# A change to a kernel

A Trainium2 kernel in Tile for eight cores. Each change is traced through the code before it is run; then its result is given, and at the end why.

## The inputs

From the reference program:

~~~python
D_MODEL = 1024
BATCH = 1
SEQ = 1024
DEPTH = 1
DEC_BATCH = 1
DEC_SEQ = 4096
PAST_LEN = 128
HEAD_DIM = 64
N_HEADS = 8
KV_HEADS = 2
GROUP = N_HEADS // KV_HEADS
D_ATTN = N_HEADS * HEAD_DIM
D_KV = KV_HEADS * HEAD_DIM
D_CONV = D_MODEL // 2
CONV_GROUPS = 8
D_MIX = D_ATTN + D_CONV
WINDOW = 128
BLOCK = 128
KEY_SPAN = BLOCK + 2 * WINDOW
CONV_K = 31
CONV_PAD = (CONV_K - 1) // 2
PROJ_WIDTH = D_ATTN + 2 * D_KV + D_ATTN + 2 * D_CONV + D_CONV
SPLITS = (D_ATTN, D_ATTN + D_KV, D_ATTN + 2 * D_KV, 2 * D_ATTN + 2 * D_KV,
          2 * D_ATTN + 2 * D_KV + 2 * D_CONV)
EPS = 1e-6
NEG = -1e30
kernel_name = "hymba_swa_conformer_encoder"
_drawn_inputs = setup_float32
def setup_float32(seed: int = 0) -> dict:
    key = jax.random.key(0)
    ks = jax.random.split(key, 12)
    f32 = jnp.float32
    x_prompt = jax.random.normal(ks[0], (BATCH, SEQ, D_MODEL), f32)
    x_sample = jax.random.normal(ks[1], (DEC_BATCH, DEC_SEQ, D_MODEL), f32)
    norm_g = 1.0 + 0.02 * jax.random.normal(ks[2], (DEPTH, D_MODEL), f32)
    w_in = jax.random.normal(ks[3], (DEPTH, D_MODEL, PROJ_WIDTH), f32) * D_MODEL ** -0.5
    attn_sink = 0.5 * jax.random.normal(ks[4], (DEPTH, N_HEADS), f32)
    dw_w = jax.random.normal(ks[5], (DEPTH, CONV_K, D_CONV), f32) * CONV_K ** -0.5
    dw_b = 0.02 * jax.random.normal(ks[6], (DEPTH, D_CONV), f32)
    conv_ln_g = 1.0 + 0.02 * jax.random.normal(ks[7], (DEPTH, D_CONV), f32)
    conv_ln_b = 0.02 * jax.random.normal(ks[8], (DEPTH, D_CONV), f32)
    w_out = jax.random.normal(ks[9], (DEPTH, D_MIX, D_MODEL), f32) * D_MIX ** -0.5
    final_g = 1.0 + 0.02 * jax.random.normal(ks[10], (D_MODEL,), f32)
    return {"x_prompt": x_prompt, "x_sample": x_sample, "norm_g": norm_g, "w_in": w_in,
            "attn_sink": attn_sink, "dw_w": dw_w, "dw_b": dw_b, "conv_ln_g": conv_ln_g,
            "conv_ln_b": conv_ln_b, "w_out": w_out, "final_g": final_g}
def setup_float32(seed=0):
    import zlib
    import numpy as np
    out = dict(_drawn_inputs(seed))
    spreads = {}
    factors = {'norm_g': 6.787,
     'attn_sink': 8.0,
     'dw_b': 18.662,
     'conv_ln_g': 34.932,
     'conv_ln_b': 35.617,
     'final_g': 8.497}
    for name, (base, spread) in spreads.items():
        noise = np.random.default_rng([zlib.crc32(name.encode()), seed]).standard_normal(out[name].shape)
        drawn = base * np.exp(spread * noise) if base else spread * noise
        out[name] = __import__('jax').numpy.asarray(drawn.astype(out[name].dtype))
    for name, factor in factors.items():
        out[name] = (out[name] * factor).astype(out[name].dtype)
    return out
def setup_inputs():
    return {k: jnp.asarray(v).astype(jnp.bfloat16) for k, v in setup_float32(0).items()}
~~~

## The kernel

This version passes the check below.

~~~python
import numpy as np
from concourse import bass, mybir
from concourse.libnrt import PhysicalAddress
from concourse.replica_groups import get_dma_mask_from_physical, logical_to_physical_core_id
BF = mybir.dt.bfloat16
F32 = mybir.dt.float32
ACT = mybir.ActivationFunctionType
ALU = mybir.AluOpType
D = 1024
NB = 5
T = NB * 128
EPS = 1e-6
SEG = (0, 544)
PADT = 704
GROUPS = [list(range(8))]
def input_shard_spec():
    ax = ("core_a", "core_b", "hbm")
    return {"x_prompt": (None, ax, None), "x_sample": (None, ax, None)}
def _tables():
    q = np.arange(128)[:, None]
    j = np.arange(384)[None, :]
    dist = np.abs(q - j + 128)
    far = np.where(dist <= 128, dist, 1e33).astype(np.float32)
    stack = (np.arange(128)[:, None] % 32 == np.arange(32)[None, :]).astype(np.float32)
    ident = np.eye(128, dtype=np.float32)
    edge = np.zeros((8, 2), np.float32)
    edge[0, 0] = 1e33
    edge[7, 1] = 1e33
    return ident, far, stack, edge
def kernel(tc, ins, outs):
    nc = tc.nc
    V, G, A, PE, SP = nc.vector, nc.gpsimd, nc.scalar, nc.tensor, nc.sync
    ident_np, far_np, stack_np, edge_np = _tables()
    ident_d = nc.inline_tensor(ident_np, "k_ident")
    far_d = nc.inline_tensor(far_np, "k_far")
    stack_d = nc.inline_tensor(stack_np, "k_stack")
    edge_d = nc.inline_tensor(edge_np, "k_edge")
    w_in = ins["w_in"][0]
    w_out_d = ins["w_out"][0]
    pid = nc.partition_id()
    from contextlib import ExitStack
    from itertools import chain, repeat
    with ExitStack() as top:
        a = top.enter_context(tc.sbuf_pool(name="a", bufs=1))
        ov = top.enter_context(tc.sbuf_pool(name="ov", bufs=1))
        wk = top.enter_context(tc.sbuf_pool(name="wk", bufs=2))
        psum = top.enter_context(tc.psum_pool(name="ps", bufs=2))
        top.enter_context(tc.manual_schedule(engines={nc.gpsimd.engine}))
        x = a.tile([128, NB, D], BF, name="x")
        mixT = a.tile([128, 8, T], BF, name="mixT")
        w_out = a.tile([128, 8, D], BF, name="w_out")
        fg = a.tile([128, D], BF, name="fg")
        ident = a.tile([128, 128], BF, name="ident")
        mhalf = a.tile([128, 8], F32, name="mhalf")
        gate = a.tile([128, 8, T], BF, name="gate")
        qT = a.tile([128, 4, T], BF, name="qT")
        kv = a.tile([128, 2, 9, 128], BF, name="kv")
        def over(shape, dt, name, offset):
            return ov.tile(shape, dt, name=name, offset=offset)
        h2 = over([128, 4, PADT], BF, "h2", 97792)
        hT = over([128, 8, T], BF, "hT", 75264)
        identf = over([128, 128], F32, "identf", 74752)
        kvr = over([128, 10, 768], BF, "kvr", 54272)
        her = over([128, 10, 256], BF, "her", 16384)
        dw = over([32, 512], BF, "dw", 72704)
        V.memset(dw[:], 0.0)
        A.dma_start(out=identf[:], in_=ident_d[:, :])
        ng = a.tile([128, 8], BF, name="ng")
        G.dma_start(out=ng[:], in_=ins["norm_g"][0].rearrange("(k p) -> p k", p=128))
        for tb in range(4):
            SP.dma_start(out=x[:, tb, :], in_=ins["x_sample"][0, tb * 128:(tb + 1) * 128, :])
        SP.dma_start(out=x[:, 4, :], in_=ins["x_prompt"][0])
        w = {}
        offs = {"kv": (512, 256, 16384), "u": (1280, 1024, 0), "ga": (768, 512, 37888), "q": (0, 512, 21504),
                "gc": (2304, 512, 46080)}
        for name, (c0, n, off) in offs.items():
            w[name] = over([128, 8, n], BF, "w_" + name, off)
        pieces = [("q", 0, 512, 4), ("u", 512, 512, 2), ("u", 0, 512, 2), ("ga", 0, 512, 4),
                  ("gc", 0, 512, 8)]
        SP.dma_start(out=w["kv"][:], in_=w_in[:, 512:768].rearrange("(k p) n -> p k n", p=128))
        far = over([128, 384], F32, "far", 69632)
        SP.dma_start(out=far[:], in_=far_d[:, :])
        SP.dma_start(out=dw[0:31, :], in_=ins["dw_w"][0])
        prm = a.tile([128, 3, 4], BF, name="prm")
        for i, nm in enumerate(("dw_b", "conv_ln_g", "conv_ln_b")):
            SP.dma_start(out=prm[:, i, :], in_=ins[nm][0].rearrange("(b p) -> p b", p=128))
        sinkb = a.tile([128, 8], BF, name="sinkb")
        SP.dma_start(out=sinkb[:], in_=ins["attn_sink"][0:1, :].broadcast_to([128, 8]))
        stackf = a.tile([128, 32], F32, name="stackf")
        SP.dma_start(out=stackf[:], in_=stack_d[:, :])
        for name, h, m, kk in pieces:
            c0 = offs[name][0]
            for k in range(0, 8, kk):
                SP.dma_start(out=w[name][:, k:k + kk, h:h + m],
                             in_=w_in[k * 128:(k + kk) * 128, c0 + h:c0 + h + m].rearrange("(k p) n -> p k n", p=128))
        SP.dma_start(out=w_out[:], in_=w_out_d.rearrange("(k p) n -> p k n", p=128))
        V.memset(mhalf[:], -0.5)
        for s in (0, 9):
            V.memset(kvr[:, s, :], 0.0)
        V.memset(h2[:, :, 542:544], 0.0)
        V.memset(h2[:, :, 702:704], 0.0)
        he = a.tile([128, 4, 4, 16], BF, name="he")
        V.memset(he[:], 0.0)
        onesm = a.tile([128, 128], BF, name="onesm")
        V.memset(onesm[:], 1.0 / 512)
        ones1 = a.tile([128, 128], BF, name="ones1")
        V.memset(ones1[:], 1.0)
        V.tensor_copy(ident[:], identf[:])
        ident4 = a.tile([128, 128], BF, name="ident4")
        V.tensor_scalar(ident4[:], identf[:], 4.0, None, ALU.mult)
        ngf = a.tile([128, 8], F32, name="ngf")
        V.tensor_copy(ngf[:], ng[:])
        ss = a.tile([128, NB], F32, name="ss")
        rr = a.tile([128, NB], F32, name="rr")
        kp = psum.tile([128, 512], F32, name="kp", tag="s", bufs=3)
        vp = psum.tile([128, 512], F32, name="vp", tag="s", bufs=3)
        kvp = psum.tile([128, 2, 128], F32, name="kvp", tag="s", bufs=3)
        xn, tp = {}, {}
        def square(tb):
            junk = wk.tile([128, D], BF, name="junk", tag="t1")
            A.activation(junk[:], x[:, tb, :], ACT.Square, scale=1.0 / 32, accum_out=ss[:, tb:tb + 1])
            G.tensor_scalar(ss[:, tb:tb + 1], ss[:, tb:tb + 1], EPS, 0.0, ALU.add, ALU.add)
            G.tensor_tensor(rr[:, tb:tb + 1], ss[:, tb:tb + 1], mhalf[:, 0:1], ALU.pow)
        def normed(tb):
            xn[tb] = wk.tile([128, D], BF, name="xn", tag="t2")
            V.tensor_scalar(xn[tb][:], x[:, tb, :], rr[:, tb:tb + 1], None, ALU.mult)
            tp[tb] = psum.tile([128, 8, 128], BF, name="tp", tag="t")
            for k in range(8):
                PE.transpose(tp[tb][:, k, :], xn[tb][:, k * 128:(k + 1) * 128], ident[:])
        def moved(tb):
            tok = slice(tb * 128, (tb + 1) * 128)
            V.tensor_tensor(hT[:, :, tok], tp[tb][:], ngf[:].unsqueeze(2).broadcast_to([128, 8, 128]), ALU.mult)
        def keys(tb):
            tok = slice(tb * 128, (tb + 1) * 128)
            ko = kp[:, tok] if tb < 4 else kvp[:, 0, :]
            vo = vp[:, tok] if tb < 4 else kvp[:, 1, :]
            for k in range(8):
                PE.matmul(ko, w["kv"][:, k, 0:128], hT[:, k, tok], start=k == 0, stop=k == 7)
            for k in range(8):
                PE.matmul(vo, hT[:, k, tok], w["kv"][:, k, 128:256], start=k == 0, stop=k == 7)
        dve_order = ExitStack()
        dve_order.enter_context(tc.manual_schedule(engines={nc.vector.engine}))
        with tc.manual_schedule(engines={nc.tensor.engine}):
            for tb in range(NB):
                square(tb)
            normed(0)
            normed(1)
            for tb in range(NB):
                moved(tb)
                if tb + 2 < NB:
                    normed(tb + 2)
                keys(tb)
        wq2 = over([128, 8, 4, 2, 64], BF, "wq2", 29696)
        for g in range(2):
            V.tensor_copy(wq2[:, :, :, g, :], w["q"][:, :, g * 256:(g + 1) * 256].rearrange("p k (i n) -> p k i n", i=4))
        A.copy(kv[:, 0, 1:5, :].rearrange("p b t -> p (b t)"), kp[:])
        A.copy(kv[:, 1, 1:5, :].rearrange("p b t -> p (b t)"), vp[:])
        A.copy(kv[:, :, 7, :], kvp[:])
        kve = a.tile([128, 2, 3, 128], BF, name="kve")
        for e, s in enumerate((7, 4, 1)):
            V.tensor_copy(kve[:, :, e, :], kv[:, :, s, :])
        edge = a.tile([128, 2], F32, name="edge")
        G.dma_start(out=edge[:], in_=edge_d[bass.ds(pid, 1), :].broadcast_to([128, 2]))
        G.dma_start(out=fg[:], in_=ins["final_g"][None, :].broadcast_to([128, D]))
        bias = [over([128, 8, 384], BF, "bias0", 85504), over([128, 8, 384], BF, "bias1", 91648),
                a.tile([128, 8, 384], BF, name="bias2"), a.tile([128, 8, 384], BF, name="bias3")]
        def build_bias(v):
            fv = far
            if v:
                fv = over([128, 384], F32, "farv%d" % v, 71168)
                G.tensor_copy(fv[:], far[:])
                if v & 1:
                    G.tensor_scalar(fv[:, 0:128], far[:, 0:128], edge[:, 0:1], 0.0, ALU.add, ALU.add)
                if v & 2:
                    G.tensor_scalar(fv[:, 256:384], far[:, 256:384], edge[:, 1:2], 0.0, ALU.add, ALU.add)
            for h in range(8):
                G.tensor_scalar(bias[v][:, h, :], fv[:], -(2.0 ** -(h + 1)), 0.0, ALU.mult, ALU.add)
        build_bias(0)
        with tc.collective(replica_groups=GROUPS, shared_outs=[kvr[:]], sems=1) as cc:
            inc = cc.remote_dma_broadcast_einops(kvr[:, 1:9, :], kve[:].rearrange("p a b c -> p (a b c)"),
                                                 remote_sem=cc.sems[0], repeat="R p f -> S p R f")
            cc.wait_inc(cc.sems[0], inc, acquire=[kvr[:]])
        prmf = a.tile([128, 3, 4], F32, name="prmf")
        hprm = a.tile([128, 3, 4], F32, name="hprm")
        sink = a.tile([128, 8], F32, name="sink")
        nsink = a.tile([128, 8], F32, name="nsink")
        stack = a.tile([128, 32], BF, name="stack")
        wst = a.tile([128, 16, 8], BF, name="wst")
        wc = a.tile([128, 128, 32], BF, name="wc")
        def params():
            V.tensor_copy(prmf[:], prm[:])
            V.tensor_scalar(hprm[:], prm[:], 0.5, None, ALU.mult)
            V.tensor_copy(sink[:], sinkb[:])
            V.tensor_scalar(nsink[:], sinkb[:], -1.0, None, ALU.mult)
            V.tensor_copy(stack[:], stackf[:])
            dwT = over([32, 16, 32], BF, "dwT", 73728)
            V.transpose(dwT[:].rearrange("p a b -> p (a b)"), dw[:])
            for j in range(4):
                V.tensor_scalar(wst[32 * j:32 * j + 32, :, :], dwT[:, :, j::4], 0.5, None, ALU.mult)
        def build_wc():
            G.tensor_tensor(wc[:], stack[:].unsqueeze(1).broadcast_to([128, 128, 32]),
                            wst[:].rearrange("p a k -> p (a k)").unsqueeze(2).broadcast_to([128, 128, 32]), ALU.mult)
        def banks(tags):
            while True:
                yield from tags
        def proj(wt, c0, big, small, late=False):
            for k in range(8):
                lhsT = wt[:, k, c0:c0 + 128]
                PE.matmul(big, lhsT, hT[:, k, 0:512], start=k == 0, stop=k == 7)
                if not late:
                    PE.matmul(small, lhsT, hT[:, k, 512:640], start=k == 0, stop=k == 7)
                yield
            if late:
                for k in range(8):
                    PE.matmul(small, wt[:, k, c0:c0 + 128], hT[:, k, 512:640], start=k == 0, stop=k == 7)
                yield
        BUFS = {"m": 2, "p": 1, "s": 3, "t": 2}
        def bank(tag):
            return psum.tile([128, 512], F32, name="bk_" + tag, tag=tag, bufs=BUFS[tag])
        def gates(nm, tags):
            pp = bank("p")
            o = 0 if nm == "ga" else 4
            for i in range(4):
                pb = bank(next(tags))
                yield from proj(w[nm], i * 128, pb[:], pp[:, i * 128:(i + 1) * 128], i == 0)
                tg = wk.tile([128, 512], BF, name="tg")
                A.activation(tg[:], pb[:], ACT.Tanh, scale=0.5)
                V.scalar_tensor_tensor(gate[:, o + i, 0:512], tg[:], 1.0, pb[:], ALU.add, ALU.mult)
            tg = wk.tile([128, 512], BF, name="tg")
            A.activation(tg[:], pp[:], ACT.Tanh, scale=0.5)
            V.scalar_tensor_tensor(gate[:, o:o + 4, 512:640], tg[:].rearrange("p (i t) -> p i t", i=4), 1.0,
                                   pp[:].rearrange("p (i t) -> p i t", i=4), ALU.add, ALU.mult)
        def drain(gen):
            for _ in gen:
                pass
        params()
        dve_order.close()
        def queries():
            qp = bank("p")
            for i in range(4):
                qb = bank("m")
                yield from proj(wq2[:].rearrange("p k i g n -> p k (i g n)"), i * 128, qb[:], qp[:, i * 128:(i + 1) * 128])
                A.mul(qT[:, i, 0:512], qb[:], 0.125)
            A.mul(qT[:, :, 512:640], qp[:].rearrange("p (i t) -> p i t", i=4), 0.125)
        done, ungated = set(), []
        bias_of = (bias[1], bias[0], bias[0], bias[2], bias[3])
        def attention(tb, fill):
            bt = bias_of[tb]
            fill = iter(fill) if isinstance(fill, tuple) else repeat(fill)
            s0 = tb if tb < 4 else 6
            tok = slice(tb * 128, (tb + 1) * 128)
            nm_ = wk.tile([128, 8], F32, name="nm_")
            sm = wk.tile([128, 8], F32, name="sm")
            av = wk.tile([128, 8, 64], F32, name="av", bufs=1)
            def scores(i):
                ps = []
                for g in range(2):
                    sp_ = psum.tile([128, 384], F32, name="sp_", tag="s", bufs=3)
                    PE.matmul(sp_[:], qT[64 * g:64 * g + 64, i, tok],
                              kv[64 * g:64 * g + 64, 0, s0:s0 + 3, :].rearrange("p a t -> p (a t)"),
                              start=True, stop=True)
                    ps.append(sp_)
                out = []
                for g in range(2):
                    h = 4 * g + i
                    V.tensor_tensor_reduce(ps[g][:], ps[g][:], bt[:, h, :], -1.0, nsink[:, h:h + 1],
                                           ALU.add, ALU.min, nm_[:, h:h + 1])
                    p = wk.tile([128, 384], BF, name="p", bufs=4)
                    A.activation(p[:], ps[g][:], ACT.Exp, bias=nm_[:, h:h + 1], scale=-1.0, accum_out=sm[:, h:h + 1])
                    out.append(p)
                return out
            nxt = scores(0)
            yield next(fill)
            for i in range(4):
                cur = nxt
                if i < 3:
                    nxt = scores(i + 1)
                yield next(fill)
                ptv = psum.tile([128, 512], F32, name="ptv", tag="t", bufs=2)
                pt = ptv[:].bitcast(BF)
                for g in range(2):
                    for kb in range(3):
                        c = (g * 3 + kb) * 128
                        PE.transpose(pt[:, c:c + 128], cur[g][:, kb * 128:(kb + 1) * 128], ident[:])
                pts = wk.tile([128, 2, 3, 128], BF, name="pts")
                (V.tensor_copy if i % 2 else A.copy)(pts[:].rearrange("p g k t -> p (g k t)"), pt[:, 0:768])
                yield next(fill)
                if i == 3:
                    es = wk.tile([128, 8], F32, name="es")
                    V.tensor_tensor(es[:], nm_[:], sink[:], ALU.add)
                    A.activation(es[:], es[:], ACT.Exp)
                    den = wk.tile([128, 8], F32, name="den")
                    V.tensor_tensor(den[:], es[:], sm[:], ALU.add)
                    V.tensor_scalar(den[:], den[:], 0.5, None, ALU.mult)
                    rd = wk.tile([128, 8], F32, name="rd")
                    V.reciprocal(rd[:], den[:])
                for g in range(2):
                    for kb in range(3):
                        PE.matmul(ptv[:, 384 + 64 * g:448 + 64 * g], pts[:, g, kb, :],
                                  kv[:, 1, s0 + kb, 64 * g:64 * g + 64], start=kb == 0, stop=kb == 2)
                A.copy(av[:, i::4, :], ptv[:, 384:512].rearrange("p (g d) -> p g d", g=2))
            ao = wk.tile([128, 8, 64], BF, name="ao")
            V.tensor_tensor(ao[:], av[:], rd[:].unsqueeze(2).broadcast_to([128, 8, 64]), ALU.mult)
            yield 2 * next(fill)
            aoT = psum.tile([128, 4, 128], BF, name="aoT", tag="t", bufs=2)
            for i in range(4):
                PE.transpose(aoT[:, i, :], ao[:].rearrange("p h d -> p (h d)")[:, i * 128:(i + 1) * 128], ident[:])
            if "ga" in done:
                V.tensor_tensor(mixT[:, 0:4, tok], aoT[:], gate[:, 0:4, tok], ALU.mult)
            else:
                V.tensor_copy(mixT[:, 0:4, tok], aoT[:])
                ungated.append(tok)
        hc = over([128, 4, T], BF, "hc", 97792)
        def conv_mm(pb, b, k, src):
            for q in range(4):
                PE.matmul(pb(slice(32 * q, 32 * q + 32)), wc[:, (4 * b + q) * 8 + k, :], src(st[:, b, q, :], 4 * k),
                          start=k == 0, stop=k == 7, tile_position=(0, 32 * q))
        def conv_a():
            for h in range(2):
                pb = bank("m")
                for b in (2 * h, 2 * h + 1):
                    o = b % 2 * 256
                    for k in range(8):
                        conv_mm(lambda r: pb[r, o:o + 256], b, k, lambda s_, c: s_[:, 128 + c:384 + c])
                        yield
                for b in (2 * h, 2 * h + 1):
                    o = b % 2 * 256
                    A.activation(hc[:, b, 0:256], pb[:, o:o + 256], ACT.Identity, bias=prmf[:, 0, b:b + 1])
        def conv_b():
            for b in range(4):
                pb = bank("m")
                for k in range(8):
                    conv_mm(lambda r: pb[r, 0:256].rearrange("p (a t) -> p a t", a=2), b, k,
                            lambda s_, c: s_[:, c:c + 512].rearrange("p (a t) -> p a t", a=4)[:, 0::3, :])
                    yield
                for k in range(8):
                    conv_mm(lambda r: pb[r, 256:384], b, k, lambda s_, c: s_[:, 544 + c:672 + c])
                    if k % 4 == 3:
                        yield
                A.activation(hc[:, b, 256:640], pb[:, 0:384], ACT.Identity, bias=prmf[:, 0, b:b + 1])
        rbs = a.tile([128, T], BF, name="rbs")
        def conv_norm(c0, c1, waits):
            n = c1 - c0
            for _ in range(waits[0]):
                yield
            pn = bank("p")
            for b in range(4):
                PE.matmul(pn[:, 0:n], onesm[:], hc[:, b, c0:c1], start=b == 0, stop=b == 3)
            sq = over([128, 4, n], BF, "sq%d" % c0, 81920)
            for b in range(4):
                V.tensor_tensor(hc[:, b, c0:c1], hc[:, b, c0:c1], pn[:, 0:n], ALU.subtract)
                (A.activation(sq[:, b, :], hc[:, b, c0:c1], ACT.Square) if b % 2 == 0 else
                 G.tensor_tensor(sq[:, b, :], hc[:, b, c0:c1], hc[:, b, c0:c1], ALU.mult))
            for _ in range(waits[1]):
                yield
            nb = n // 128
            for t in range(nb):
                for b in range(4):
                    PE.matmul(pn[:, n + t:n + t + 1], sq[:, b, t * 128:(t + 1) * 128], onesm[:, 0:1],
                              start=b == 0, stop=b == 3)
            ve = wk.tile([128, 8], F32, name="ve")
            V.tensor_scalar(ve[:, 0:nb], pn[:, n:n + nb], EPS, None, ALU.add)
            rs = wk.tile([128, 8], F32, name="rs")
            G.tensor_tensor(rs[:, 0:nb], ve[:, 0:nb], mhalf[:, 0:nb], ALU.pow)
            dg = wk.tile([128, 3, 128], BF, name="dg")
            for t in range(nb):
                V.tensor_scalar(dg[:, t, :], ident[:], rs[:, t:t + 1], None, ALU.mult)
            for _ in range(waits[2]):
                yield
            PE.matmul(pn[:, 0:n], ones1[:], dg[:, 0:nb, :].rearrange("p a t -> p (a t)"), start=True, stop=True)
            A.copy(rbs[:, c0:c1], pn[:, 0:n])
        def conv_out(h0, t0, n):
            z0 = wk.tile([128, 4, n], BF, name="z0", tag="t1")
            tz = wk.tile([128, 4, n], BF, name="tz", tag="t2")
            V.tensor_tensor(z0[:], hc[:, :, h0:h0 + n], rbs[:, h0:h0 + n].unsqueeze(1).broadcast_to([128, 4, n]), ALU.mult)
            for b in range(4):
                A.activation(tz[:, b, :], z0[:, b, :], ACT.Tanh, scale=hprm[:, 1, b:b + 1], bias=hprm[:, 2, b:b + 1])
                V.tensor_scalar(z0[:, b, :], z0[:, b, :], prmf[:, 1, b:b + 1], prmf[:, 2, b:b + 1], ALU.mult, ALU.add)
            for b in (0, 2):
                (G if b else V).tensor_tensor(z0[:, b:b + 2, :], z0[:, b:b + 2, :], gate[:, 4 + b:6 + b, t0:t0 + n], ALU.mult)
                V.scalar_tensor_tensor(mixT[:, 4 + b:6 + b, t0:t0 + n], tz[:, b:b + 2, :], 1.0, z0[:, b:b + 2, :],
                                       ALU.add, ALU.mult)
        ev = {1: (0, "e1"), 2: (16384, "e2"), 0: (32768, "e0"), 3: (49152, "e3"), 4: (65536, "e4")}
        cnt = [0]
        P2P = (1, 2, 0, 4, 3)
        def norm_b():
            yield from conv_norm(256, 640, (3, 11, 9))
        def out_b():
            conv_out(256, 0, 128)
            conv_out(384, 384, 256)
        def along(g, h):
            for _ in g:
                next(h, None)
                yield 1
            drain(h)
        last = ExitStack()
        slots = {}
        def open_last():
            for tb in P2P:
                slots[tb] = over([128, 8, D], BF, ev[tb][1], ev[tb][0])
            slots["cc"] = last.enter_context(tc.collective(replica_groups=GROUPS,
                                                           shared_outs=[slots[tb][:] for tb in P2P], sems=2 * len(P2P) + 2))
        def send(tb, o):
            every, cc = slots[tb], slots["cc"]
            for arm in tc.SwitchCoreId([mybir.EngineType.Pool], n=128):
                rank = arm.logical % 8
                root = arm.logical - rank
                dst = [logical_to_physical_core_id(root + r, arm.node_id_4) for r in range(8)]
                to = PhysicalAddress.from_phys(dst[0], node_id=arm.node_id_4)
                masks = [get_dma_mask_from_physical(d, dst[0]) for d in dst]
                if rank == 0:
                    cc.wait_entry_barrier(synchronizes=[every[:]])
                for sem, rows in parts(tb):
                    if rank:
                        cc.remote_dma(every[rows, rank, :], o[rows, :], remote_sem=cc.sems[sem], pid=to.pnc,
                                      routing_id=to.rid, dma_engine_mask=masks[rank])
                    else:
                        cc.wait_inc(cc.sems[sem], sum(m.bit_count() for m in masks[1:]), acquire=[every[rows]])
            return every
        def parts(tb):
            if tb == P2P[0]:
                return [(n, slice(32 * n, 32 * n + 32)) for n in range(4)]
            n = 2 + 2 * P2P.index(tb)
            return [(n, slice(0, 64)), (n + 1, slice(64, 128))]
        def output(tb, tg="m"):
            n_ = cnt[0]
            cnt[0] += 1
            o = over([128, D], BF, "o%d" % tb, 85504 + 2048 * n_)
            s2 = wk.tile([128, 4], F32, name="s2")
            ps = [bank(tg), bank(tg)]
            for n in range(2):
                PE.matmul(ps[n][:], ident4[:], x[:, tb, n * 512:(n + 1) * 512], start=True, stop=False)
                yield
            for k0 in (0, 4):
                for n in range(2):
                    for k in range(k0, k0 + 4):
                        PE.matmul(ps[n][:], mixT[:, k, tb * 128:(tb + 1) * 128], w_out[:, k, n * 512:(n + 1) * 512],
                                  start=False, stop=k == 7)
                        yield
            for n in range(2):
                junk = wk.tile([128, 512], BF, name="junk2")
                A.activation(junk[:], ps[n][:], ACT.Square, scale=1.0 / 32, accum_out=s2[:, n:n + 1])
            G.tensor_scalar(s2[:, 2:3], s2[:, 0:1], s2[:, 1:2], 16 * EPS, ALU.add, ALU.add)
            G.tensor_tensor(s2[:, 3:4], s2[:, 2:3], mhalf[:, 0:1], ALU.pow)
            V.scalar_tensor_tensor(o[:, 0:512], ps[0][:], s2[:, 3:4], fg[:, 0:512], ALU.mult, ALU.mult)
            A.activation(o[:, 512:1024], ps[1][:], ACT.Copy, scale=s2[:, 3:4])
            V.tensor_tensor(o[:, 512:1024], o[:, 512:1024], fg[:, 512:1024], ALU.mult)
            every = send(tb, o)
            if tb < 4:
                dst = outs[1][0].rearrange("(r b p) f -> b p r f", r=8, b=4)[tb]
            else:
                dst = outs[0][0].rearrange("(r p) f -> p r f", r=8)
            SP.dma_start(out=dst[:, 0, :], in_=o[:], cond=pid == 0)
            for _, rows in parts(tb):
                SP.dma_start(out=dst[rows, 1:8, :], in_=every[rows, 1:8, :], cond=pid == 0)
        def mix(main, filler):
            for n in main:
                for _ in range(n):
                    next(filler, None)
        def seq(*gens):
            for g in gens:
                for _ in g:
                    yield 1
        for s in (0, 9):
            V.memset(her[:, s, :], 0.0)
        def conv_in():
            for b in range(4):
                if b % 2 == 0:
                    pp = bank("p")
                    pv = pp[:].rearrange("p (b e t) -> p b e t", b=2, e=2)
                gb, vb = bank("m"), bank("m")
                yield from proj(w["u"], 512 + b * 128, gb[:], pv[:, b % 2, 0, :], b % 2 == 0)
                tg = wk.tile([128, 512], BF, name="tg")
                A.activation(tg[:], gb[:], ACT.Tanh, scale=0.5)
                yield from proj(w["u"], b * 128, vb[:], pv[:, b % 2, 1, :])
                V.scalar_tensor_tensor(h2[:, b, 15:527], tg[:], 1.0, vb[:], ALU.add, ALU.mult)
                if b % 2:
                    tg = wk.tile([128, 512], BF, name="tg")
                    tp_ = tg[:, 0:256].rearrange("p (b t) -> p b t", b=2)
                    A.activation(tp_, pv[:, :, 0, :], ACT.Tanh, scale=0.5)
                    V.scalar_tensor_tensor(h2[:, b - 1:b + 1, 559:687], tp_, 1.0, pv[:, :, 1, :], ALU.add, ALU.mult)
            for e, o in enumerate((559, 15, 687 - 15, 527 - 15)):
                V.tensor_copy(he[:, :, e, 0:15], h2[:, :, o:o + 15])
        top.enter_context(tc.manual_schedule(engines={nc.tensor.engine}))
        coll = ExitStack()
        cc = coll.enter_context(tc.collective(replica_groups=GROUPS, shared_outs=[her[:]], sems=1))
        build_bias(1)
        kvr6 = kvr[:].rearrange("p s (a e t) -> p s a e t", a=2, e=3)
        G.tensor_copy(kv[:, :, 0, :], kvr6[:, bass.ds(pid, 1), :, 1, :].squeeze(1))
        G.tensor_copy(kv[:, :, 6, :], kvr6[:, bass.ds(pid, 1), :, 0, :].squeeze(1))
        G.tensor_copy(kv[:, :, 5, :], kvr6[:, bass.ds(pid + 2, 1), :, 2, :].squeeze(1))
        G.tensor_copy(kv[:, :, 8, :], kvr6[:, bass.ds(pid + 2, 1), :, 0, :].squeeze(1))
        build_bias(3)
        build_bias(2)
        build_wc()
        st = over([128, 4, 4, PADT], BF, "st", 0)
        def exchange():
            inc = cc.remote_dma_broadcast_einops(her[:, 1:9, :], he[:].rearrange("p a b c -> p (a b c)"),
                                                 remote_sem=cc.sems[0], repeat="R p f -> S p R f")
            cc.wait_inc(cc.sems[0], inc, acquire=[her[:]])
            coll.close()
            her6 = her[:].rearrange("p s (b e t) -> p s b e t", b=4, e=4)
            G.tensor_copy(h2[:, :, 544:559], her6[:, bass.ds(pid, 1), :, 2, 0:15].squeeze(1))
            G.tensor_copy(h2[:, :, 0:15], her6[:, bass.ds(pid, 1), :, 3, 0:15].squeeze(1))
            G.tensor_copy(h2[:, :, 687:702], her6[:, bass.ds(pid + 2, 1), :, 0, 0:15].squeeze(1))
            G.tensor_copy(h2[:, :, 527:542], her6[:, bass.ds(pid + 2, 1), :, 1, 0:15].squeeze(1))
            for q in range(4):
                for j in range(4):
                    (SP if j % 2 else G).dma_start(out=st[32 * j:32 * j + 32, :, q, 0:PADT - 3],
                                                   in_=h2[32 * q:32 * q + 32, :, j:j + PADT - 3])
        def stream():
            yield from queries()
            yield from conv_in()
            exchange()
            yield from gates("ga", banks(("m",)))
            done.add("ga")
            for tok in ungated:
                G.tensor_tensor(mixT[:, 0:4, tok], mixT[:, 0:4, tok], gate[:, 0:4, tok], ALU.mult)
            yield from gates("gc", banks(("m",)))
            yield from conv_a()
            yield from along(conv_b(), conv_norm(0, 256, (3, 10, 7)))
            conv_out(0, 128, 256)
            open_last()
            yield from along(seq(output(1), output(2, "s")), norm_b())
            out_b()
            yield from output(0)
        f = stream()
        for _ in range(9):
            next(f)
        mix(chain(attention(1, (8, 4, 4, 4, 4, 3, 3, 3, 3, 3)), *(attention(tb, n) for tb, n in ((2, 4), (0, 4), (4, 4), (3, 6)))), f)
        drain(f)
        drain(output(4, "t"))
        drain(output(3, "s"))
        last.close()
~~~

## The check

Each version is built for the chip and then run in the instruction-level simulator with its race detector on. The run must end, and the outputs must be finite and agree with the reference within bounds. A version can fail by a data race, a semaphore race, a deadlock, NaN or inf, wrong values, a read of memory that it has not written, or a refusal by the build. The simulator fills memory that was never written with NaN and refuses most reads of bytes that still belong to an earlier tile. Tile gives a tile its slot at its first write; tiles of one tag take their slots in the order in which the code first writes them, while other ready work may be reordered; a deadlock over slots is found when the kernel is built.

## Change 1, to the kernel above

~~~diff
--- before.py
+++ after.py
@@ -218,14 +218,22 @@
         def bank(tag):
             return psum.tile([128, 512], F32, name="bk_" + tag, tag=tag, bufs=BUFS[tag])
         def gates(nm, tags):
-            pp = bank("p")
             o = 0 if nm == "ga" else 4
             for i in range(4):
                 pb = bank(next(tags))
-                yield from proj(w[nm], i * 128, pb[:], pp[:, i * 128:(i + 1) * 128], i == 0)
+                for k in range(8):
+                    PE.matmul(pb[:], w[nm][:, k, i * 128:(i + 1) * 128], hT[:, k, 0:512], start=k == 0, stop=k == 7)
+                    yield
                 tg = wk.tile([128, 512], BF, name="tg")
                 A.activation(tg[:], pb[:], ACT.Tanh, scale=0.5)
                 V.scalar_tensor_tensor(gate[:, o + i, 0:512], tg[:], 1.0, pb[:], ALU.add, ALU.mult)
+            pp = bank("p")
+            for i in range(4):
+                for k in range(8):
+                    PE.matmul(pp[:, i * 128:(i + 1) * 128], w[nm][:, k, i * 128:(i + 1) * 128], hT[:, k, 512:640],
+                              start=k == 0, stop=k == 7)
+                    if k % 4 == 3:
+                        yield
             tg = wk.tile([128, 512], BF, name="tg")
             A.activation(tg[:], pp[:], ACT.Tanh, scale=0.5)
             V.scalar_tensor_tensor(gate[:, o:o + 4, 512:640], tg[:].rearrange("p (i t) -> p i t", i=4), 1.0,
@@ -346,7 +354,7 @@
             pn = bank("p")
             for b in range(4):
                 PE.matmul(pn[:, 0:n], onesm[:], hc[:, b, c0:c1], start=b == 0, stop=b == 3)
-            sq = over([128, 4, n], BF, "sq%d" % c0, 81920)
+            sq = over([128, 4, n], BF, "sq%d" % c0, 81920 if c0 else 37888)
             for b in range(4):
                 V.tensor_tensor(hc[:, b, c0:c1], hc[:, b, c0:c1], pn[:, 0:n], ALU.subtract)
                 (A.activation(sq[:, b, :], hc[:, b, c0:c1], ACT.Square) if b % 2 == 0 else
@@ -422,12 +430,12 @@
                 return [(n, slice(32 * n, 32 * n + 32)) for n in range(4)]
             n = 2 + 2 * P2P.index(tb)
             return [(n, slice(0, 64)), (n + 1, slice(64, 128))]
-        def output(tb, tg="m"):
+        def output(tb, tg=("m", "m")):
             n_ = cnt[0]
             cnt[0] += 1
             o = over([128, D], BF, "o%d" % tb, 85504 + 2048 * n_)
             s2 = wk.tile([128, 4], F32, name="s2")
-            ps = [bank(tg), bank(tg)]
+            ps = [bank(t) for t in tg]
             for n in range(2):
                 PE.matmul(ps[n][:], ident4[:], x[:, tb, n * 512:(n + 1) * 512], start=True, stop=False)
                 yield
@@ -516,19 +524,20 @@
             done.add("ga")
             for tok in ungated:
                 G.tensor_tensor(mixT[:, 0:4, tok], mixT[:, 0:4, tok], gate[:, 0:4, tok], ALU.mult)
-            yield from gates("gc", banks(("m",)))
             yield from conv_a()
-            yield from along(conv_b(), conv_norm(0, 256, (3, 10, 7)))
+            yield from along(gates("gc", banks(("m",))), conv_norm(0, 256, (3, 8, 5)))
             conv_out(0, 128, 256)
-            open_last()
-            yield from along(seq(output(1), output(2, "s")), norm_b())
-            out_b()
-            yield from output(0)
+            yield from conv_b()
         f = stream()
         for _ in range(9):
             next(f)
-        mix(chain(attention(1, (8, 4, 4, 4, 4, 3, 3, 3, 3, 3)), *(attention(tb, n) for tb, n in ((2, 4), (0, 4), (4, 4), (3, 6)))), f)
+        mix(chain(attention(1, (8, 4, 4, 4, 4, 3, 3, 3, 3, 3)), *(attention(tb, n) for tb, n in ((2, 4), (0, 4), (4, 4)))), f)
         drain(f)
-        drain(output(4, "t"))
-        drain(output(3, "s"))
+        open_last()
+        drain(along(seq(output(1), output(2, ("s", "s"))), norm_b()))
+        out_b()
+        f = seq(output(0), output(4, ("p", "m")))
+        mix(attention(3, 3), f)
+        drain(f)
+        drain(output(3, ("s", "s")))
         last.close()
~~~

### Trace

1. The diff in order, effects only.
 - `gates`: `pp = bank("p")` moves below the four `pb` passes. Small columns become four consecutive groups. Touches tags m and p, `hT`, `w[nm]`.
 - `conv_norm`: `sq0` goes from offset 81920 to 37888; `sq256` stays.
 - `output`: `tg` becomes a pair of tags.
 - `stream`: order is now gates ga, `conv_a`, gates gc along `conv_norm(0, 256, (3, 8, 5))`, `conv_out(0, 128, 256)`, `conv_b`. The outputs leave the stream.
 - Tail: attention 3 leaves the first `mix`. `open_last`, outputs 1 and 2 with `norm_b`, `out_b`, attention 3 mixed with outputs 0 and 4, then output 3.

2. Does the new `gates` corrupt accumulation? For i=0, k runs 0..7 into `pb` with start at 0 and stop at 7, the same operands that `proj` gave for `big`. In `pp`, i=0 completes columns 0:128 before i=1 starts at 128, and so on to 384:512. By the PSUM page of the Trainium skill, a starting matmul clears bits of the whole bank, not data. Each earlier group is finished by then, so its sums survive. All 512 columns are written before `A.activation(tg[:], pp[:]...)`. Output is 128 x 128 fp32, within one bank.

3. Can tag p (one buffer) be wanted by two live tiles? In gates ga, `pp` follows the last `pp` of `conv_in`, whose readers, the Tanh and the `h2` write, are already issued. For gates gc, `along` advances the gates once and then `conv_norm` once. `conv_norm` yields 3, takes `pn` on its 4th advance, reaches the sums on the 12th and the broadcast matmul and `A.copy(rbs...)` on the 17th. Gates gc has 32 yields before `bank("p")`, so `pp` is first written after the last use of `pn` in code order. The manual TensorE order therefore never places a `pp` matmul before work that frees `pn`.

4. Does `sq0` at 37888 hit live bytes? It is 4 x 256 x 2 = 2048 bytes, 37888 to 39936. `w_ga` occupies 37888 to 46080; its last reads are the small groups of gates ga, all traced before `conv_a`. `wq2` ends at 29696 + 8192 = 37888, touching but not overlapping. `w_gc` begins at 46080. The later `e0` covers 32768 to 49152, but is opened after the sums that read `sq0`. The old place lay within `hT` (75264 to 85504), which gates gc still reads; hence the move matters, and the new place is free of it.

5. Does `hT` or `w_gc` now live into someone else's tile? `sq256` is 3072 bytes, 81920 to 84992, over `hT`; `norm_b` runs after the stream is drained, so gates gc has been issued. `e4` (65536 to 81920) and `e3` (49152 to 65536) also come after, in `open_last`. `st` (0 to 22528) lies under `e1` and `e2`; `conv_b` reads it last, and `drain(f)` precedes `open_last`. Releases are thus all earlier in code than the new owners.

6. Is `conv_a` fed in time? It reads `st`, filled by DMAs in `exchange()`, which is called before gates ga. `wc` comes from `build_wc()`, earlier on Pool. `hc` overlays `h2`, whose last readers are those DMAs. TensorE waiting at `conv_a` therefore holds up nothing that Pool needs.

7. Does `conv_out(0, 128, 256)` have its inputs? It reads `hc` 0:256, `rbs` 0:256 and `gate[4:8]` over tokens 128:384. `along` drains both generators first, so gate columns from gc are written, and `hc` 0:256 was written by `conv_a`. `conv_b` writes `hc` 256:640, disjoint, and finishes before `norm_b` reads it.

8. Is the gating of attention output done exactly once? Stream yields: queries 32, `conv_in` 66, gates ga 40, total 138. The first 9 plus attention 1 (8+16+12+6 = 42) plus attentions 2 and 0 (44 each) make 139 advances. The 139th passes `done.add("ga")` and gates the tokens of 1 and 2. Attention 0 then sees "ga" and multiplies directly, as do 4 and 3. Each block is gated once whichever side of the boundary it falls.

9. How far does the first `mix` go? After attention 4, 183 advances, against 138 + 32 + 40 + 40 = 250. `drain(f)` finishes gates gc and `conv_b`. Attention holds tags s and t, the stream m and p: no shared bank tag.

10. Banks in the tail. Output 1 takes m, m; `norm_b` takes p and ends on its 24th advance (3 + 11 + 9 waits), during output 2, which holds s, s. Attention 3 takes s (three) and needs the evacuation of output 2, already in code. Output 0 takes m, m, and its evacuation precedes output 4, which takes p and m. Output 3 takes s, s after attention 3. No generator holds a slot that another needs before its own release.

11. Could the root's waits in `send` deadlock with attention 3? Pool order is send 1, send 2, `out_b` multiplies, send 0, send 4, send 3, the order of `P2P`. On rank 0, the evacuation of output 2 sits behind the wait of send 1. That wait needs the other ranks' block 1 transfers, and these ranks take no `wait_inc` in `send`. `open_last` on the root needs only finished local work. Attention 3 puts nothing on Pool, so the `SwitchCoreId` of output 0, met at advance 19 of 33, splits nothing of it on that engine.

12. Are outputs fed? Tokens of 1 and 2 are 128:384, from the first `conv_out`; `out_b` gives 0:128 and 384:640 before outputs 0, 4, 3. Attention halves of 1, 2, 0, 4 precede the tail, and output 3 follows attention 3. The `o` tiles count 0..4 from 85504 over `bias0` and `bias1`, used only by attentions 1, 2 and 0; attention 3 uses `bias[2]`, in pool `a`.

13. `output(1)` and `output(0)` now receive the default pair `("m", "m")`, and every other call passes a pair, so `[bank(t) for t in tg]` makes two banks with keys in `BUFS`. `seq` yields 1 and `mix` ignores the value; `attention(3, 3)` goes through `repeat`.

14. Weighing: no step found a fault. The riskiest new access is `sq0` over `w_ga` while gates gc still reads `hT`; it is closed by `yield from gates("ga", ...)` standing wholly before `conv_a`. The next is tag p, closed by 17 advances against 32. The forecast is a pass, with some doubt left for the cross-core waits now traced inside attention 3.

Verdict before the run: it passes the check (chance of passing: 86 in 100).

### Result

The version passed the check.

## Why change 1 passed

A near version deadlocked:

~~~text
concourse.bass_interp.DeadlockException: Deadlock detected!
Tile sq0_1393 (needed by I-1395, InstActivation from kernel.py::352) is waiting for a slot of tag 'offset=81920 bytes=2048 bufs=1 align_bytes=32' of pool 'ov' (bufs=1); live tiles on the bytes of that tag's free slots: hT_125.
Tile bk_p_1382 (needed by I-1422, InstMatmult from kernel.py::215) is waiting for a slot of tag 'p' of pool 'ps' (bufs=1); all of that tag's slots are held by bk_p_1388.
If the tiles on a line above must be live at the same time, raise bufs= for their tag or give some of them another tag.
[cut]
~~~

From that version to this one:

~~~diff
--- before.py
+++ after.py
@@ -219,12 +219,20 @@
             return psum.tile([128, 512], F32, name="bk_" + tag, tag=tag, bufs=BUFS[tag])
         def gates(nm, tags):
-            pp = bank("p")
             o = 0 if nm == "ga" else 4
             for i in range(4):
                 pb = bank(next(tags))
-                yield from proj(w[nm], i * 128, pb[:], pp[:, i * 128:(i + 1) * 128], i == 0)
+                for k in range(8):
+                    PE.matmul(pb[:], w[nm][:, k, i * 128:(i + 1) * 128], hT[:, k, 0:512], start=k == 0, stop=k == 7)
+                    yield
                 tg = wk.tile([128, 512], BF, name="tg")
                 A.activation(tg[:], pb[:], ACT.Tanh, scale=0.5)
                 V.scalar_tensor_tensor(gate[:, o + i, 0:512], tg[:], 1.0, pb[:], ALU.add, ALU.mult)
+            pp = bank("p")
+            for i in range(4):
+                for k in range(8):
+                    PE.matmul(pp[:, i * 128:(i + 1) * 128], w[nm][:, k, i * 128:(i + 1) * 128], hT[:, k, 512:640],
+                              start=k == 0, stop=k == 7)
+                    if k % 4 == 3:
+                        yield
             tg = wk.tile([128, 512], BF, name="tg")
             A.activation(tg[:], pp[:], ACT.Tanh, scale=0.5)
@@ -347,5 +355,5 @@
             for b in range(4):
                 PE.matmul(pn[:, 0:n], onesm[:], hc[:, b, c0:c1], start=b == 0, stop=b == 3)
-            sq = over([128, 4, n], BF, "sq%d" % c0, 81920)
+            sq = over([128, 4, n], BF, "sq%d" % c0, 81920 if c0 else 37888)
             for b in range(4):
                 V.tensor_tensor(hc[:, b, c0:c1], hc[:, b, c0:c1], pn[:, 0:n], ALU.subtract)
~~~

The reordering makes gates gc run alongside `conv_norm(0, 256, (3, 8, 5))`, so two resources are wanted at once: the single bank of tag p, and bytes 81920 to 83968, which lie inside `hT` (75264 to 85504).

The near version kept `pp = bank("p")` at the head of `gates` and `sq` at 81920 for both calls. Its message names both: `sq0` waits for the bytes held by `hT_125`, and `bk_p_1382` waits for tag p, held by `bk_p_1388`. Line 215 is the late `small` matmul of `proj`, so `bk_p_1382` is the `pp` of gates gc, and `bk_p_1388`, made after it and just before `sq0_1393`, is the `pn`. `hT` stays live because the remaining gc matmuls read it. These stand behind a `pp` matmul that needs `pn` released, and `pn` cannot be released before `sq0` is written and summed.

Here `81920 if c0 else 37888` puts `sq0` at 37888 to 39936, inside `w_ga`, whose last readers precede `conv_a`. And `pp` is created after 32 yields, while `conv_norm` issues its last use of `pn` on advance 17. Both edges of the cycle are gone. The rule, a tile gets its slot at first write, comes from the task's statement of the check; the cycle comes from the message. That either edit alone would suffice is not run.

On a chip. No chip run of this version is shown, and a pass in the simulator leaves that open.

The trace in hindsight. The forecast was right. Steps 3 and 4 decided it, and the near version's message names exactly those two places.

Step 11 is false where it says "On rank 0, the evacuation of output 2 sits behind the wait of send 1" and takes this for a wait for the other ranks' block 1 transfers: `cc.wait_inc` has no `block_collective=True`, so it executes nothing here and itself holds no engine; later accesses to the rows in `acquire=` wait. The conclusion of no deadlock stands. The last doubt in step 14, cross-core waits inside attention 3, rested on that reading.

The counts recheck: 32 + 66 + 40 = 138 stream yields, 9 + 42 + 44 + 44 = 139 advances, 17 against 32, and `sq0` 37888 to 39936. The pass settles slots at the build, and ordering in the simulator only.

To carry over. When two generators are newly interleaved on a manually ordered engine, list every single-buffer tag and fixed-offset tile that both need, and compare the advance of one's last use with the advance of the other's first write.
